# A change to a kernel

A Trainium2 kernel in raw Bass. Each change is traced through the code before it is run; then its result is given, and at the end why.

## The inputs

From the reference program:

~~~python
D_MODEL = 1024
BATCH = 1
SEQ = 512
DEPTH = 2
CTX_LEN = 256
GRID_W = 64
N_EVEN = (DEPTH + 1) // 2
N_ODD = DEPTH // 2
N_ADA = 9
D_FF = 2816
HY_WIDTH = 512
RG_WIDTH = 512
EV_IN = 3 * HY_WIDTH + 2 * RG_WIDTH
EV_MIX = HY_WIDTH + RG_WIDTH
HY_SHORT = 3
HY_EMB = 33
HY_BANDS = (HY_EMB - 1) // 2
HY_FILT_HIDDEN = 64
HY_TARGET = 1e-2
HY_DECAY_PCT_SHORT = 0.3
HY_DECAY_PCT_LONG = 1.5
HY_MAX_DECAY = math.log(HY_TARGET) / HY_DECAY_PCT_SHORT
HY_MIN_DECAY = math.log(HY_TARGET) / HY_DECAY_PCT_LONG
HY_SHIFT = 0.05
RG_CONV = 4
RG_PAD_L = 2
RG_PAD_R = 1
RG_BLOCKS = 8
RG_BLOCK_DIM = RG_WIDTH // RG_BLOCKS
RG_C = 8.0
MLA_HEADS = 16
MLA_Q_LORA = 768
MLA_KV_LORA = 256
MLA_NOPE = 64
MLA_ROPE = 32
MLA_V = 64
MLA_IN = MLA_Q_LORA + MLA_KV_LORA + MLA_ROPE
MLA_SCALE = (MLA_NOPE + MLA_ROPE) ** -0.5
ROPE_AXIS_PAIRS = MLA_ROPE // 4
ROPE_BASE = 10000.0
Q_BLOCK = 128
ALPHA = (2.0 * DEPTH) ** 0.25
BETA = (8.0 * DEPTH) ** -0.25
LN_EPS = 1e-6
RMS_EPS = 1e-6
~~~

The reference program's inputs, by name, type and shape:

~~~text
x: float32 [1, 512, 1024]
c: float32 [1, 1024]
ctx: float32 [1, 256, 1024]
c_ctx: float32 [1024]
ada_w: float32 [2, 1024, 9216]
ada_b: float32 [2, 9216]
ln_g: float32 [2, 3, 1024]
ln_b: float32 [2, 3, 1024]
ffn_w_in: float32 [2, 2, 1024, 5632]
ffn_w_out: float32 [2, 2, 2816, 1024]
ev_w_in: float32 [1, 1024, 2560]
ev_w_out: float32 [1, 1024, 1024]
hy_conv_w: float32 [1, 3, 1536]
hy_conv_b: float32 [1, 1536]
hy_filt_w1: float32 [1, 33, 64]
hy_filt_b1: float32 [1, 64]
hy_filt_w2: float32 [1, 64, 64]
hy_filt_b2: float32 [1, 64]
hy_filt_w3: float32 [1, 64, 1024]
hy_sin_freq: float32 [1, 2, 64]
hy_bias: float32 [1, 512]
rg_conv_w: float32 [1, 4, 512]
rg_conv_b: float32 [1, 512]
rg_a_w: float32 [1, 2, 8, 64, 64]
rg_a_b: float32 [1, 2, 512]
rg_x_w: float32 [1, 2, 8, 64, 64]
rg_x_b: float32 [1, 2, 512]
rg_lambda: float32 [1, 2, 512]
mla_w_in: float32 [1, 1024, 1056]
mla_q_norm: float32 [1, 768]
mla_kv_norm: float32 [1, 256]
mla_w_q_up: float32 [1, 768, 1536]
mla_w_kv_up: float32 [1, 256, 2048]
mla_w_out: float32 [1, 1024, 1024]
~~~

## The kernel

This version passes the check below. Parts that the changes do not touch are left out, as marked.

~~~python
import math
from contextlib import ExitStack
import numpy as np
import concourse.bass as bass
from concourse import mybir
P = 128
D = 1024
KC = D // P
LAT, CTX = 512, 256
TOK = LAT + CTX
SEGS = ((0, LAT), (LAT, CTX))
HALF = TOK // 2
# ... lines 13 to 16 left out
FI = FC // 2
# ... lines 18 to 27 left out
HC = HY // P
# ... lines 29 to 33 left out
TB = TOK // P
LB, CB_ = LAT // P, CTX // P
# ... lines 36 to 40 left out
MH = 16
NOPE, ROPE, VD = 64, 32, 64
QD = NOPE + ROPE
QL, KVL = 768, 256
QC_, KVC = QL // P, KVL // P
SCALE = QD ** -0.5
# ... lines 47 to 52 stand in the diff
def vec_rows():
    at = 0
    for name, rows in (("ada_b", NM), ("c", KC), ("c_ctx", KC), ("ln_g", DEPTH * 3 * KC), ("ln_b", DEPTH * 3 * KC),
                       ("hy_conv_w", 3 * 3 * HC), ("hy_conv_b", 3 * HC), ("hy_bias", HC), ("rg_conv_w", 4 * HC),
                       ("rg_conv_b", HC), ("rg_a_b", 2 * HC), ("rg_x_b", 2 * HC), ("rg_lambda", 2 * HC),
                       ("mla_q_norm", 6), ("mla_kv_norm", 2)):
        VEC[name] = (at, rows)
# ... lines 60 to 90 left out
VT = -(-VROWS // P)
def vec_pieces():
    pieces = []
    for name, (at, rows) in VEC.items():
        done = 0
# ... lines 96 to 101 left out
def build(nc, A, out):
    stack = ExitStack()
    def sem(name):
        return nc.alloc_semaphore(name)
    BASE = 16512
    free = [BASE]
    def sb(name, shape, dt=F32, at=None):
        size = 4 * int(np.prod(shape[1:]))
        if at is None:
            at = free[0]
            free[0] += -(-size // 32) * 32
        assert at + size <= 229344, (name, at + size - 229344)
        return nc.alloc_sbuf_tensor_at(name, list(shape), dt, offset=at)
    X = sb("X", [P, KC, TOK])
    h_at = free[0]
    HHI = sb("HHI", [P, KC, TOK], F32R)
    HLO = sb("HLO", [P, KC, TOK], F32R)
    SQ = sb("SQ", [P, KC, TOK], F32, at=h_at)
    RAW = [sb(f"RAW{s}", [P, 1024]) for s in range(2)]
    w_at = free[0]
    WHI = {s: sb(f"WHI{s}", [P, 2048], F32R) for s in "AB"}
    WLO = {s: sb(f"WLO{s}", [P, 2048], F32R) for s in "AB"}
    r1 = free[0]
    WHI["W"] = sb("WHIW", [P, 2048], F32R)
    WLO["W"] = sb("WLOW", [P, 2048], F32R)
    GM = {s: sb(f"GM{s}", [P, TOK]) for s in "AB"}
    GHI = {s: sb(f"GHI{s}", [P, TOK], F32R) for s in "AB"}
    GLO = {s: sb(f"GLO{s}", [P, TOK], F32R) for s in "AB"}
# ... lines 130 to 133 left out
    VECS = sb("VECS", [P, VT * P])
    MOD = sb("MOD", [P, NM, 2])
    NCOEF = DEPTH * 3
    CG = sb("CG", [P, NCOEF + 1, KC, 2])
    CB = sb("CB", [P, NCOEF + 1, KC, 2])
    AG = sb("AG", [P, NCOEF + 1, KC])
    AB = sb("AB", [P, NCOEF + 1, KC])
    GATE = sb("GATE", [P, DEPTH * 3, KC, 2])
    ID = sb("ID", [P, P])
    ONES = sb("ONES", [P, P])
    EPS = sb("EPS", [P, 1])
    ZERO = sb("ZERO", [P, 1])
# ... lines 146 to 148 left out
    r2 = free[0]
# ... lines 150 to 152 left out
    def region(start, end):
        at = [start]
        def place(name, shape, dt=F32):
            size = -(-4 * int(np.prod(shape[1:])) // 32) * 32
            t = sb(name, shape, dt, at=at[0])
            at[0] += size
            assert at[0] <= end, (name, at[0] - end)
            return t
        return place
# ... lines 162 to 165 left out
    place = region(r2 + 17408, TOP)
    TH_ = {n: [place(f"TH{n}{k}", [P, 2, HALF], F32R) for k in range(2)] for n in (1, 2)}
    TL_ = {n: [place(f"TL{n}{k}", [P, 2, HALF], F32R) for k in range(2)] for n in (1, 2)}
# ... lines 169 to 173 left out
    place = region(r1 + 34816, r1_end)
    TH_[3] = [place(f"TH3{k}", [P, 2, HALF], F32R) for k in range(2)]
    TL_[3].append(place("TL31", [P, 2, HALF], F32R))
    place = region(w_at, r1 + 16384)
# ... lines 178 to 184 left out
    place = region(h_at, h_at + 49152)
    FILT = place("FILT", [P, TB, 2, HY])
    FWDL = place("FWDL", [P, LB, LB, 2, P])
    FWDC = place("FWDC", [P, CB_, CB_, 2, P])
    place = region(r1 + 16384, r1_end)
    WINT = place("WINT", [P, TB, 2, HY])
    place = region(r2 + 17408, TOP)
# ... lines 192 to 195 left out
    place = region(r1, r1_end)
# ... lines 197 to 201 left out
    place = region(r2, TOP)
# ... lines 203 to 207 left out
    place = region(w_at, r1)
# ... lines 209 to 216 left out
    for n in range(2):
        place = region(h_at + 24576 * n, h_at + 24576 * n + 12288)
        SLAB.append(place(f"SLAB{n}", [P, 1024]))
        KFS.append(place(f"KFS{n}", [P, 2, HY]))
        TMP.append(place(f"TMP{n}", [P, HY]))
    place = region(r2, TOP)
# ... lines 223 to 254 stand in the diff
    place = region(r2 + 4096, TOP)
# ... lines 256 to 262 stand in the diff
    STAT = [place(f"STAT{z}", [P, 4]) for z in range(2)]
    OUT = sb("OUT", [P, LAT // P, D], F32, at=h_at)
    KF = nc.dram_tensor("filter_spectra", (LB + CB_, P, 2, HY), F32, kind="Internal").ap()
    PSALL = nc.alloc_psum_tensor("PSALL", [P, 8, 512], F32)
    PS = [PSALL[:, b, :] for b in range(8)]
# ... lines 268 to 275 left out
    hi_done, lo_done = sem("hi_done"), sem("lo_done")
    pe = {s: sem(f"pe_{s}") for s in "ABW"}
    silu = {s: sem(f"silu_{s}") for s in "AB"}
    mul = {s: sem(f"mul_{s}") for s in "AB"}
    ghi = {s: sem(f"ghi_{s}") for s in "AB"}
    glo = {s: sem(f"glo_{s}") for s in "AB"}
# ... lines 282 to 293 left out
    slab_in, kfs_in = [sem(f"slab_in{n}") for n in range(2)], [sem(f"kfs_in{n}") for n in range(2)]
    inv_in = [sem(f"inv_in{n}") for n in range(1 + LB)]
# ... lines 296 to 301 stand in the diff
    wq_main, wq_swap, wq_ok, wk_hi, wk_ok = (sem(n) for n in ("wq_main", "wq_swap", "wq_ok", "wk_hi", "wk_ok"))
    q_pe, k_pe, q_rot, q_hi, q_lo, k_ev, k_hi, k_lo = (
        sem(n) for n in ("q_pe", "k_pe", "q_rot", "q_hi", "q_lo", "k_ev", "k_hi", "k_lo"))
    s_pe, s_max, s_nb, s_exp, s_inv, s_norm, t_pe, pt_hi, pt_lo, av_pe, o_tmp, o_add = (
        sem(n) for n in ("s_pe", "s_max", "s_nb", "s_exp", "s_inv", "s_norm", "t_pe", "pt_hi", "pt_lo", "av_pe", "o_tmp", "o_add"))
    g_hi, g_lo, g_mix, g_pe, g_p1, g_add = (sem(f"seven_{n}") for n in ("hi", "lo", "mix", "pe", "p1", "add"))
    t_mix, t_hi, t_lo = (sem(f"t_{n}") for n in ("mix", "hi", "lo"))
# ... lines 309 to 317 left out
    plan = {}
    def stage(name, **steps):
        plan[name] = Counts(**count)
        for k, v in steps.items():
            count[k] += v
    def ffn_plan(name, S, ada=0):
        stage(name, ada=ada, q=6 * FI, A=S * FI, B=S * FI, W=KC * S * FI, evac=KC * S * FI, g=FI, gB=FI - 1 + S, gs=S * FI)
    def ln_plan(name, S):
        stage(name, ln=S, h=KC * S)
# ... lines 327 to 332 left out
    stage("ev_in", q=20, A=15, B=15, taken=40)
    stage("ev_out", q=8, A=6, B=3, W=3, evac=16)
    ln_plan("ln1", 2)
    ffn_plan("ffn1", 2, ada=N_ADA)
# ... lines 337 to 343 stand in the diff
    stage("final", ln=1)
    def raw_slot(q):
# ... lines 346 to 357 left out
    def gate_bank(s, v):
        return PS[6 + v][:, 0:LAT] if s == 0 else PS[6][:, CTX * v:CTX * v + CTX]
# ... lines 360 to 362 left out
        return PS[(6, 0)[n % 2] + v][:, :]
    def forward_slab(n):
# ... lines 365 to 377 stand in the diff
    MAIN = [((0, 0, QD, 0),), ((0, 0, NOPE, NOPE), (NOPE, 0, ROPE, 0))]
    SPL_N = 2 + 5 + 14 + 5
    CONVS = [("rg", n) for n in range(HC)] + [("hy", c) for n in range(HC) for c in (4 + n, 8 + n)] + [("hy", n) for n in range(HC)]
    CONV_END = []
    for n, (kind, c) in enumerate(CONVS):
        CONV_END.append((CONV_END[-1] if n else 0) + (4 if kind == "rg" else 4 if 8 <= c else 3))
# ... lines 384 to 394 left out
    def blocks_of(part):
        H = (HHI, HLO)[part]
        T = (TH_, TL_)[part]
# ... lines 398 to 414 left out
    def h_slot(name, a, m):
# ... lines 416 to 418 left out
        first = h + KC * a
# ... lines 420 to 429 left out
    def _(sp):
        rows = {}
        for name, src in (("ada_b", A["ada_b"].rearrange("l (r n) -> (l r) n", n=P)),
                          ("c", A["c"].rearrange("a (r n) -> (a r) n", n=P)),
                          ("c_ctx", A["c_ctx"].rearrange("(r n) -> r n", n=P)),
                          ("ln_g", A["ln_g"].rearrange("l j (r n) -> (l j r) n", n=P)),
                          ("ln_b", A["ln_b"].rearrange("l j (r n) -> (l j r) n", n=P)),
                          ("hy_conv_w", A["hy_conv_w"].rearrange("l j (r n) -> (l j r) n", n=P)),
# ... lines 438 to 447 left out
        for name, first, t, r, n in vec_pieces():
            sp.dma_start(VIN[r:r + n, t, :], rows[name][first:first + n, :]).then_inc(vin_in, 16)
        for n, src in enumerate((A["hy_filt_b1"][0], A["hy_filt_b2"][0], A["hy_sin_freq"][0, 0], A["hy_sin_freq"][0, 1])):
            sp.dma_start(FVEC[:, n:n + 1], src.rearrange("(p a) -> p a", a=1)).then_inc(flt_in, 16)
        for dst, src in ((FEATS, A["feats"]), (FW1, A["hy_filt_w1"][0]), (FW2, A["hy_filt_w2"][0]), (FW3, A["hy_filt_w3"][0])):
# ... lines 453 to 462 left out
        def ffn_load(w_in, w_out, slot, u, half, q, i=0):
            if not (isinstance(i, int) and q + 6 * i < 2):
                sp.wait_ge(lo_done, q - 1 + 6 * i)
            dst = RAW[raw_slot(q)][:, :]
            if slot == "W":
                src = w_out[bass.ds((2 * u + half) * P, P), :]
            else:
                src = w_in.rearrange("(k p) (c n) -> p k c n", p=P, n=P)[
                    :, :, bass.ds(half * FC + 2 * u + (slot == "B"), 1), :].squeeze(2)
                dst = dst.rearrange("p (k n) -> p k n", k=KC)
# ... lines 473 to 507 left out
        def proj_load(w, chunk, q):
            sp.wait_ge(lo_done, q - 1)
            sp.dma_start(RAW[raw_slot(q)][:, :].rearrange("p (k n) -> p k n", k=KC),
                         w.rearrange("(k p) (c n) -> p k c n", p=P, n=P)[:, :, chunk, :])\
                .then_inc(raw_in[raw_slot(q)], 16)
# ... lines 513 to 522 left out
        sp.wait_ge(lo_done, plan["ev_out"].q)
# ... lines 524 to 546 left out
        for m in range(2, KC):
            proj_load(A["ev_w_out"][0], m, plan["ev_out"].q + m)
# ... lines 549 to 554 stand in the diff
            w = min(P, w_in.shape[2] - at)
            sp.dma_start(RAW[raw_slot(q)][:, 0:KC * w].rearrange("p (k n) -> p k n", k=KC), w_in[:, :, at:at + w])\
                .then_inc(raw_in[raw_slot(q)], 16)
            if n == 1:
# ... lines 559 to 570 stand in the diff
            sp.dma_start(WRAW[h % 2][:, :, :], wq[:, :, h, :]).then_inc(wr_in[h % 2], 16)
        def key_load(i):
            if i >= 1:
# ... lines 574 to 590 stand in the diff
            sp.wait_ge(fin_cp, 2 * (t + 1))
            sp.dma_start(out[0, t * P:(t + 1) * P, :], OUT[:, t, :]).then_inc(out_in, 16)
        sp.wait_ge(out_in, 16 * (LAT // P))
    @block.gpsimd
    def _(pool):
        pool.memset(ID[:, :], 0.0).then_inc(const_ok, 1)
        pool.memset(ONES[:, :], 1.0).then_inc(const_ok, 1)
        pool.memset(EPS[:, :], LN_EPS).then_inc(const_ok, 1)
        pool.memset(SC[:, :, :], 0.0).then_inc(const_ok, 1)
        pool.memset(ZERO[:, :], 0.0).then_inc(const_ok, 1)
# ... lines 601 to 603 left out
        def ada_loads(l, n0, group, i=0):
# ... lines 605 to 657 left out
        def swap_parts(h, t):
            at = QD if h % 2 == 0 else ROPE
            src = WRAW[h % 2][:, :, NOPE:QD].rearrange("p k (a f j) -> p k a f j", a=2, f=2)
            dst = t[:, :, at:at + ROPE].rearrange("p k (a f j) -> p k a f j", a=2, f=2)
            return [(src[:, :, :, 1 - f, :], dst[:, :, :, f, :]) for f in range(2)]
        def weights_swapped(h):
            pool.wait_ge(wr_in[h % 2], 16 * (h // 2 + 1))
            if h >= 2:
                pool.wait_ge(q_pe, h - 1)
            for src, dst in swap_parts(h, WQH[h % 2]):
                same(dst, src).then_inc(wq_swap, 1)
        def weights_low(h):
            pool.wait_ge(wq_main, h + 1)
            pool.wait_ge(wq_swap, 2 * h + 2)
            hi, lo = WQH[h % 2], WQL[h % 2]
            parts = [(src, d, l) for (src, d), (_, l) in zip(swap_parts(h, hi), swap_parts(h, lo))]
            for src, at, n, to in MAIN[h % 2]:
                parts.append((WRAW[h % 2][:, :, src:src + n], hi[:, :, to:to + n], lo[:, :, to:to + n]))
            for src, d, l in parts:
                x = pool.tensor_tensor(l, src, d.bitcast(F32), ALU.subtract)
            x.then_inc(wq_ok, 1)
        def key_weights(i):
            pool.wait_ge(wk_in, 32 * (i + 1))
            if i >= 1:
                pool.wait_ge(k_pe, 2 * i)
# ... lines 683 to 685 left out
            pool.tensor_tensor(WKL[:, :, :], raw, WKH[:, :, :].bitcast(F32), ALU.subtract).then_inc(wk_ok, 1)
        def keys_low(h):
            rows = slice(NOPE * (h % 2), NOPE * (h % 2) + NOPE)
            pool.wait_ge(k_hi, h + 1)
            pool.tensor_tensor(KLO[h % 2][rows, :], K32[rows, :], KH[h % 2][rows, :].bitcast(F32),
                               ALU.subtract).then_inc(k_lo, 1)
        def queries(h):
# ... lines 693 to 695 left out
            same(QH[h % 2][:, :], QT[h % 2][:, :]).then_inc(q_hi, 1)
            pool.wait_ge(q_hi, h + 1)
            pool.tensor_tensor(QLO[h % 2][:, :], QT[h % 2][:, :], QH[h % 2][:, :].bitcast(F32),
                               ALU.subtract).then_inc(q_lo, 1)
# ... lines 700 to 714 stand in the diff
            pool.wait_ge(wk_ok, min(i + 2, PAIRS))
# ... lines 716 to 718 left out
            if more:
                weights_swapped(2 * i + 2)
# ... lines 721 to 736 left out
    def _(act):
        act.wait_ge(tr_taken, VT)
        lam = VEC["rg_lambda"][0]
        act.activation(SPL[:, 0, :], VECS[:, lam:lam + 2 * HC], ACT.Abs).then_inc(spl, 1)
# ... lines 741 to 763 left out
        def h_make(j, name, a, m):
            s = ORDER[LN_PARTS[name]][a]
            lo, n = SEGS[s]
            h32, free = h_slot(name, a, m)
            if free:
                act.wait_ge(h_lo, free)
            act.activation(h32, X[:, m, lo:lo + n], ACT.Identity, bias=CB[:, j, m, s:s + 1],
                           scale=CG[:, j, m, s:s + 1]).then_inc(ln_h32, 1)
            act.wait_ge(ln_h32, plan[name].h + KC * a + m + 1)
            act.activation(HHI[:, m, lo:lo + n], h32, ACT.Copy).then_inc(h_hi, 1)
        def split_hi(slot, half, q, i, wait_pe):
            act.wait_ge(raw_in[raw_slot(q)], raw_value(q, i))
            if wait_pe is not None:
                act.wait_ge(pe[slot], wait_pe)
            act.activation(WHI[slot][:, 1024 * half:1024 * half + 1024], RAW[raw_slot(q)][:, :],
                           ACT.Copy).then_inc(hi_done, 1)
        def ffn(name, S, ada, nxt):
            p = plan[name]
            used = {"A": (p.A, S), "B": (p.B, S), "W": (p.W, KC * S)}
            def free_value(slot, u):
                base, per = used[slot]
# ... lines 785 to 959 left out
        def layernorm(name, S, j, nxt):
# ... lines 961 to 965 left out
            def square(a, m):
                lo, n = SEGS[ORDER[S][a]]
                act.wait_ge(ln_cen, KC * (p.ln + a) + m + 1)
                act.activation(SQ[:, m, lo:lo + n], X[:, m, lo:lo + n], ACT.Square).then_inc(ln_sq, 1)
            def root(a):
                lo, n = SEGS[ORDER[S][a]]
                act.wait_ge(ln_var, p.ln + a + 1)
                act.activation(RSTD[:, lo:lo + n], stat_bank(name, ORDER[S][a]), ACT.Sqrt, bias=EPS[:, 0:1],
                               scale=1.0 / D).then_inc(ln_std, 1)
# ... lines 975 to 1003 left out
        def even_mixer():
# ... lines 1005 to 1011 left out
            def decays(n):
# ... lines 1013 to 1021 left out
                for s in range(2):
                    lo, w = GSEGS[s]
                    act.wait_ge(gate_pe, 2 * n + s + 1)
                    for v, (dst, bias) in enumerate(((RR, ab), (IG[n % 3], xb))):
                        act.activation(dst[:, lo:lo + w], gate_bank(s, v), ACT.Sigmoid,
                                       bias=VECS[:, bias + col:bias + col + 1]).then_inc(r_sig, 1)
# ... lines 1028 to 1032 left out
            def root(n):
                act.wait_ge(r_m, n + 1)
                act.activation(TH[n % 2][:, :], TH[n % 2][:, :], ACT.Sqrt).then_inc(r_sqrt, 1)
            pad = 0
            for u in range(10):
# ... lines 1038 to 1040 left out
                base = (p.A if slot == "A" else p.B) + 3 * (u // 2)
                dst = []
# ... lines 1043 to 1096 left out
        wide("ffn2", 0, "mla_in")
        layernorm("ln3", 2, 4, "mla_in")
# ... lines 1099 to 1153 stand in the diff
                act.wait_ge(wr_in[h % 2], 16 * (h // 2 + 1))
                if h >= 2:
                    act.wait_ge(q_pe, h - 1)
                for src, _, n, to in MAIN[h % 2]:
                    x = act.activation(WQH[h % 2][:, :, to:to + n], WRAW[h % 2][:, :, src:src + n], ACT.Copy)
                x.then_inc(wq_main, 1)
            def keys_take(i, piece):
                lo, n = SEGS[piece]
                act.wait_ge(k_pe, 2 * i + piece + 1)
                if i >= 1:
                    act.wait_ge(k_lo, 2 * i)
                act.activation(K32[:, lo:lo + n], PS[7][:, 0:n], ACT.Copy).then_inc(k_ev, 1)
            def keys_high(h):
# ... lines 1167 to 1170 left out
                act.activation(KH[h % 2][rows, :], K32[rows, :], ACT.Copy).then_inc(k_hi, 1)
# ... lines 1172 to 1177 left out
            def turned(g):
# ... lines 1179 to 1181 left out
                act.activation(PTH[(g // 2) % 2][:, :, P * (g % 2):P * (g % 2) + P], TR_, ACT.Copy).then_inc(pt_hi, 1)
            def out_low(e):
# ... lines 1184 to 1186 left out
                act.activation(TMPO[e % 2][:, :], PS[6][VD:P, CTX * (e % 2):CTX * (e % 2) + CTX], ACT.Copy).then_inc(o_tmp, 1)
            def heads_high(i):
# ... lines 1189 to 1199 stand in the diff
                    g = 8 * i + s
                    if s % 2 == 0 and g >= 6:
# ... lines 1202 to 1218 left out
                    elif s == 5:
                        act.wait_ge(q_pe, MH)
# ... lines 1221 to 1241 left out
    def _(dve):
# ... lines 1243 to 1278 left out
        def mod_take(n, t, bank=4):
# ... lines 1280 to 1286 left out
        def split_lo(slot, half, q, i):
            dve.wait_ge(hi_done, q + 1 + 6 * i)
            cols = slice(1024 * half, 1024 * half + 1024)
            dve.tensor_tensor(WLO[slot][:, cols], RAW[raw_slot(q)][:, :], WHI[slot][:, cols].bitcast(F32),
                              ALU.subtract).then_inc(lo_done, 1)
# ... lines 1292 to 1424 left out
        def ffn(name, S, j, ada, t0, then, nxt, tables=None):
# ... lines 1426 to 1497 left out
                dve.tensor_tensor(GM["B"][:, lo:lo + n], GM["B"][:, lo:lo + n],
                                  PS[4][:, 0:LAT] if s == 0 else PS[2][:, CTX:2 * CTX], ALU.mult).then_inc(mul["B"], 1)
                dve.wait_ge(mul["B"], p.gs + S * (FI - 1) + e + 1)
                dve.tensor_copy(GHI["B"][:, lo:lo + n], GM["B"][:, lo:lo + n]).then_inc(ghi["B"], 1)
                dve.wait_ge(ghi["B"], p.gB + FI + e)
                dve.tensor_tensor(GLO["B"][:, lo:lo + n], GM["B"][:, lo:lo + n], GHI["B"][:, lo:lo + n].bitcast(F32),
                                  ALU.subtract).then_inc(glo["B"], 1)
# ... lines 1505 to 1550 left out
                dve.tensor_tensor(GM[slot][:, HALF:TOK], PS[1 if slot == "A" else 4][:, 0:HALF], P1[:, :],
                                  ALU.add).then_inc(g_add, 1)
            def gate_first(slot, i):
                dve.wait_ge(g_pe, 5 * seven(name, slot, i) + 3)
                dve.tensor_tensor(GM[slot][:, 0:HALF], PS[2 if slot == "A" else 5][:, 0:HALF], P1[:, :],
                                  ALU.add).then_inc(g_add, 1)
# ... lines 1557 to 1561 left out
                dve.tensor_tensor(U3[:, :], PS[0 if slot == "A" else 3][:, 0:HALF], GM[slot][:, HALF:TOK],
                                  ALU.add).then_inc(g_add, 1)
# ... lines 1564 to 1567 left out
                dve.tensor_tensor(GM[slot][:, HALF:TOK], PS[1 if slot == "A" else 4][:, 0:HALF], GM[slot][:, HALF:TOK],
                                  ALU.add).then_inc(g_add, 1)
            def up_second(slot, i):
                v = seven(name, slot, i)
                dve.tensor_tensor(P1[:, :], PS[1 if slot == "A" else 4][:, 0:HALF], U3[:, :], ALU.add).then_inc(g_add, 1)
# ... lines 1573 to 1576 left out
                dve.tensor_tensor(U3[:, :], PS[2 if slot == "A" else 5][:, 0:HALF], U3[:, :], ALU.add).then_inc(g_add, 1)
# ... lines 1578 to 1583 left out
                dve.tensor_tensor(GM[slot][:, HALF:TOK], PS[0 if slot == "A" else 3][:, 0:HALF], GM[slot][:, HALF:TOK],
                                  ALU.add).then_inc(g_add, 1)
# ... lines 1586 to 1810 left out
                dve.tensor_tensor(GM["B"][:, lo:lo + n], GM["B"][:, lo:lo + n],
                                  PS[4][:, 0:LAT] if s == 0 else PS[2][:, CTX:2 * CTX], ALU.mult).then_inc(mul["B"], 1)
                dve.wait_ge(mul["B"], p.gs + 2 * last + e + 1)
                dve.tensor_copy(GHI["B"][:, lo:lo + n], GM["B"][:, lo:lo + n]).then_inc(ghi["B"], 1)
                dve.wait_ge(ghi["B"], p.gB + FI + e)
                dve.tensor_tensor(GLO["B"][:, lo:lo + n], GM["B"][:, lo:lo + n], GHI["B"][:, lo:lo + n].bitcast(F32),
                                  ALU.subtract).then_inc(glo["B"], 1)
# ... lines 1818 to 1996 left out
        def out_chunk(name, S, j, s, m, count):
            lo, w = SEGS[s]
            k, half, slot = 3 * (m // 2 % 2), m % 2, ("ABAW" if S == 2 else "ABAB")[m // 2]
            base = plan[name].A if slot == "A" else plan[name].B if slot == "B" else plan[name].W
# ... lines 2001 to 2039 left out
        wide("ffn2", 3, 0, 0, "ln3", "mla_in")
        ln_end("ln3", 2)
        def odd_mixer():
# ... lines 2043 to 2097 stand in the diff
                    dve.wait_ge(q_lo, h - 1)
                dve.tensor_tensor(QT[h % 2][:, :], PS[7][:, :], ROT[h % 2][:, :], ALU.mult).then_inc(q_rot, 1)
            def turned(g):
                dve.wait_ge(pt_hi, g + 1)
                at = slice(P * (g % 2), P * (g % 2) + P)
                dve.tensor_tensor(PTL[(g // 2) % 2][:, :, at], TR_, PTH[(g // 2) % 2][:, :, at].bitcast(F32),
                                  ALU.subtract).then_inc(pt_lo, 1)
            def out_sum(e):
                h = e // 2
                rows, cols = slice(VD * (h % 2), VD * (h % 2) + VD), slice(CTX * (e % 2), CTX * (e % 2) + CTX)
                dve.wait_ge(o_tmp, e + 1)
# ... lines 2109 to 2114 stand in the diff
                    g = 8 * i + s
                    st = STAT[g % 2]
# ... lines 2117 to 2157 left out
    def _(te):
# ... lines 2159 to 2188 left out
        def ada_columns(n, bank=4):
# ... lines 2190 to 2208 left out
        def spectra(n):
            k, b = FREQ[n]
            T, blocks, t0 = (FWDL, LB, 0) if k == 0 else (FWDC, CB_, LB)
# ... lines 2212 to 2221 left out
        first, second = range(ADA_RING), range(ADA_RING, KC)
# ... lines 2223 to 2247 left out
        def product(out, parts, k_of, x_hi, x_lo, wait=None):
            ks = len(parts)
            for k, (w_hi, w_lo) in enumerate(parts):
                if wait is not None:
                    wait(k)
                te.matmul(out, w_hi, x_hi(k), start=(k == 0), stop=False)
                te.matmul(out, w_hi, x_lo(k), start=False, stop=False)
                x = te.matmul(out, w_lo, x_hi(k), start=False, stop=(k == ks - 1))
            return x
        def sums(name, S, a, evicted, ms=None):
            s = ORDER[S][a]
            lo, n = SEGS[s]
            count, done = adds(name, a)
# ... lines 2261 to 2554 left out
        def unit_product(name, slot, lo_at, half, s, order, wait=None, heads=None):
            lo, width = SEGS[s]
# ... lines 2557 to 2683 left out
        def odd_mixer():
# ... lines 2685 to 2718 stand in the diff
                    te.wait_ge(wq_ok, h + 1)
# ... lines 2720 to 2722 left out
                for k in range(2 * third, 2 * third + 2):
                    te.matmul(PS[7][:, :], WQH[z][:, k, :], QNH[:, k, :], start=(k == 0), stop=False)
                    te.matmul(PS[7][:, :], WQH[z][:, k, :], QNL[:, k, :], start=False, stop=False)
                    x = te.matmul(PS[7][:, :], WQL[z][:, k, :], QNH[:, k, :], start=False, stop=(k == QC_ - 1))
                if third == 2:
                    x.then_inc(q_pe, 1)
            def key_part(i, piece):
# ... lines 2730 to 2736 left out
                product(PS[7][:, 0:n], [(WKH[:, k, :], WKL[:, k, :]) for k in range(KVC)], None,
                        lambda k: KVH[:, k, lo:lo + n], lambda k: KVL_[:, k, lo:lo + n]).then_inc(k_pe, 1)
            def scores(g):
# ... lines 2740 to 2746 left out
                tok = slice(P * t, P * t + P)
# ... lines 2748 to 2758 left out
            def outputs(e, n):
# ... lines 2760 to 2766 left out
                out = PS[6][:, CTX * (e % 2):CTX * (e % 2) + CTX]
                part = (PTH, PTL)[n][e % 2]
                for t in range(TB):
                    x = te.matmul(out, VALL[:, h // 2, h % 2, t, :, :].rearrange("p a n -> p (a n)"), part[:, t, :],
# ... lines 2771 to 2787 stand in the diff
                    if s in (0, 1):
# ... lines 2789 to 2837 left out
~~~

## The check

Each version is built for the chip and then run in the instruction-level simulator with its race detector on. The run must end, and the outputs must be finite and agree with the reference within bounds. A version can fail by a data race, a semaphore race, a deadlock, NaN or inf, wrong values, a read of memory that it has not written, or a refusal by the build. The simulator fills memory that was never written with NaN and refuses most reads of bytes that still belong to an earlier tile.

## Change 1, to the kernel above

~~~diff
--- before.py
+++ after.py
@@ -47,6 +47,7 @@
 GRID_W = 64
 QT_ = LAT // P
 ADA_RING = 4
+SQ_RING = 4
 ADA_FIRST = 3
 COEF_FIRST = 5
 VEC = {}
@@ -223,32 +224,34 @@
     ROT = [place(f"ROT{z}", [P, LAT]) for z in range(2)]
     KRT = place("KRT", [P, TOK])
     KR2 = place("KR2", [P, LAT])
-    QC = place("QC", [P, QC_, LAT])
+    VRAW = place("VRAW", [P, KVC, MH * VD])
+    WVL = sb("WVL", [P, KVC, MH * VD], F32R, at=r2 + 9216)
     KV = place("KV", [P, KVC, TOK])
-    SQQ = place("SQQ", [P, QC_, LAT])
     QRS = place("QRS", [P, LAT])
     KRS = place("KRS", [P, TOK])
+    SQQ = place("SQQ", [P, SQ_RING, LAT])
     place = region(r1, r1_end)
     QNH, QNL = (place(f"QN{n}", [P, QC_, LAT], F32R) for n in "HL")
     KVH, KVL_ = (place(f"KVN{n}", [P, KVC, TOK], F32R) for n in "HL")
     QH = [place(f"QH{z}", [P, LAT], F32R) for z in range(2)]
     QLO = [place(f"QL{z}", [P, LAT], F32R) for z in range(2)]
-    place = region(w_at, r1)
-    VRAW = place("VRAW", [P, KVC, MH * VD])
-    WVH, WVL = (place(f"WV{n}", [P, KVC, MH * VD], F32R) for n in "HL")
+    WVH = sb("WVH", [P, KVC, MH * VD], F32R, at=w_at)
     PAIRS = MH // 2
     VALL = sb("VALL", [P, PAIRS, 2, TB, 2, VD], F32R, at=h_at)
     OHI = [sb(f"OHI{i}", [P, LAT], F32R, at=h_at + 6144 * i) for i in range(PAIRS)]
     OLO = [sb(f"OLO{i}", [P, LAT], F32R, at=h_at + 6144 * i + 2048) for i in range(PAIRS)]
-    place = region(w_at, w_at + 8192)
-    WQH = [place(f"WQH{z}", [P, QC_, P], F32R) for z in range(2)]
+    WQH, WQL = [], []
+    place = region(w_at - 8192, w_at)
+    for t, name in ((WQH, "WQH0"), (WQL, "WQL0")):
+        t.append(place(name, [P, QC_, P], F32R))
     WKH, WKL = (place(f"WK{n}", [P, KVC, P], F32R) for n in "HL")
+    place = region(w_at + 16384, w_at + 24576)
+    for t, name in ((WQH, "WQH1"), (WQL, "WQL1")):
+        t.append(place(name, [P, QC_, P], F32R))
+    QT = [None, place("QT1", [P, LAT])]
     place = region(w_at + 8192, w_at + 16384)
     KH = [place(f"KH{z}", [P, TOK], F32R) for z in range(2)]
     TMPO = [place(f"TMPO{z}", [VD, CTX]) for z in range(2)]
-    place = region(w_at + 16384, w_at + 24576)
-    WQL = [place(f"WQL{z}", [P, QC_, P], F32R) for z in range(2)]
-    QT = [place("QT0", [P, LAT])]
     place = region(w_at + 24576, r1)
     KLO = [place(f"KL{z}", [P, TOK], F32R) for z in range(2)]
     O32 = [place("O320", [P, LAT])] + [sb(f"O32{i}", [P, LAT], F32, at=h_at + 6144 * (i - 1) + 4096) for i in range(1, PAIRS)]
@@ -256,7 +259,7 @@
     PTH = [place(f"PTH{z}", [P, TB, 2 * P], F32R) for z in range(2)]
     PTL = [place(f"PTL{z}", [P, TB, 2 * P], F32R) for z in range(2)]
     PR = [place(f"PR{z}", [P, TOK]) for z in range(2)]
-    QT.append(place("QT1", [P, LAT]))
+    QT[0] = place("QT0", [P, LAT])
     WRAW = [place(f"WRAW{z}", [P, QC_, QD]) for z in range(2)]
     WKRAW = place("WKRAW", [P, KVC, 2, NOPE])
     K32 = place("K32", [P, TOK])
@@ -296,6 +299,7 @@
     df_pe, df_y, inv_pe, y_hy, hy_t = (sem(n) for n in ("df_pe", "df_y", "inv_pe", "y_hy", "hy_t"))
     m_taken, mr_sq, mr_pe, mr_std, mr_rs, mr_n, mr_hi, mr_lo = (
         sem(f"m_{n}") for n in ("taken", "rms_sq", "rms_pe", "rms_std", "rms_rs", "rms_n", "rms_hi", "rms_lo"))
+    qc_hi, qc_lo, rot_s = (sem(n) for n in ("qc_hi", "qc_lo", "rot_scaled"))
     rot_in, v_in, v_hi, v_lo, v_pe, v_th, v_tl, kr, krp = (
         sem(n) for n in ("rot_in", "v_in", "v_hi", "v_lo", "v_pe", "v_th", "v_tl", "kr", "krp"))
     wr_in, wk_in = [sem(f"wr_in{z}") for z in range(2)], sem("wk_in")
@@ -337,7 +341,7 @@
     ln_plan("ln2", 2)
     ffn_plan("ffn2", 2)
     ln_plan("ln3", 2)
-    stage("mla_in", q=9, A=3 + 2 + 2, B=2 + 2)
+    stage("mla_in", q=9, A=3 + 2, B=2 + 2, W=2)
     stage("mla_out", q=8, A=4, B=4, evac=8)
     ln_plan("ln4", 1)
     ffn_plan("ffn3", 1)
@@ -365,13 +369,15 @@
         return RAW[n] if n < 2 else SLAB[n % 2]
     FREQ = [(1, b) for b in range(CB_)] + [(0, b) for b in range(LB)]
     MLA_HALF = [0, 2, 3, 5, 7]
+    MLA_UNITS = {2: ("W", 0, 2, 0), 3: ("A", 3, 5, 3), 4: ("B", 2, 4, 0)}
     def KR_PARTS(raw, t):
         src = raw[:, 0:KC * ROPE].rearrange("p (k n) -> p k n", k=KC)
         dst = t[:, 0:KC * 2 * ROPE].rearrange("p (k n) -> p k n", k=KC)
         halves = lambda x: x.rearrange("p k (a f j) -> p k a f j", a=2, f=2)
         return [(src, dst[:, :, 0:ROPE])] + [(halves(src)[:, :, :, 1 - f, :], halves(dst[:, :, ROPE:2 * ROPE])[:, :, :, f, :])
                                              for f in range(2)]
-    RMS = [(KV, KVC, 0, LAT, KRS, KVL), (KV, KVC, LAT, CTX, KRS, KVL), (QC, QC_, 0, LAT, QRS, QL)]
+    RMS = [(KV, KVC, 0, LAT, KRS, KVL), (KV, KVC, LAT, CTX, KRS, KVL)]
+    V_BANKS = (2, 3, 4, 5)
     def SC_(s):
         return PSALL[:, 2 * (s % 2):2 * (s % 2) + 2, :].rearrange("p b n -> p (b n)")[:, 0:TOK]
     TR_ = PSALL[:, 4:6, :].rearrange("p b n -> p (b n)")[:, 0:TOK].rearrange("p (t n) -> p t n", t=TB)
@@ -549,6 +555,8 @@
         wide("ffn1", A["ffn_w_in"][0, 1], A["ffn_w_out"][0, 1])
         wide("ffn2", A["ffn_w_in"][1, 0], A["ffn_w_out"][1, 0])
         w_in = A["mla_w_in"][0].rearrange("(k p) n -> p k n", p=P)
+        wq = A["mla_w_q_up"][0].rearrange("(k p) (h n) -> p k h n", p=P, h=MH)
+        wkv = A["mla_w_kv_up"][0].rearrange("(k p) (h t n) -> p k h t n", p=P, h=MH, t=2)
         for n, at in enumerate(MLA_COLS):
             q = plan["mla_in"].q + n
             sp.wait_ge(lo_done, q - 1)
@@ -559,12 +567,8 @@
                 sp.wait_ge(evac, plan["ln2"].evac)
                 for z in range(2):
                     sp.dma_start(ROT[z][:, :], A["rope"][z]).then_inc(rot_in, 16)
-        wq = A["mla_w_q_up"][0].rearrange("(k p) (h n) -> p k h n", p=P, h=MH)
-        wkv = A["mla_w_kv_up"][0].rearrange("(k p) (h t n) -> p k h t n", p=P, h=MH, t=2)
-        sp.wait_ge(pe["A"], plan["mla_out"].A)
-        sp.wait_ge(pe["B"], plan["mla_out"].B)
-        for k in range(KVC):
-            sp.dma_start(VRAW[:, k, :].rearrange("p (h n) -> p h n", h=MH), wkv[:, k, :, 1, :]).then_inc(v_in, 16)
+                for k in range(KVC):
+                    sp.dma_start(VRAW[:, k, :].rearrange("p (h n) -> p h n", h=MH), wkv[:, k, :, 1, :]).then_inc(v_in, 16)
         def query_load(h):
             if h >= 2:
                 sp.wait_ge(wq_ok, h - 1)
@@ -574,17 +578,17 @@
                 sp.wait_ge(wk_ok, i)
             for k in range(KVC):
                 sp.dma_start(WKRAW[:, k, :, :], wkv[:, k, 2 * i:2 * i + 2, 0, :]).then_inc(wk_in, 16)
-        sp.wait_ge(v_pe, 2 * TB)
+        sp.wait_ge(pe["W"], plan["mla_in"].W)
         key_load(0)
         query_load(0)
         query_load(1)
-        for m in range(2):
-            proj_load(A["mla_w_out"][0], m, plan["mla_out"].q + m)
         for i in range(1, PAIRS):
             key_load(i)
             query_load(2 * i)
             query_load(2 * i + 1)
-        for m in range(2, KC):
+        sp.wait_ge(q_pe, MH - 1)
+        sp.wait_ge(k_pe, 2 * PAIRS)
+        for m in range(KC):
             proj_load(A["mla_w_out"][0], m, plan["mla_out"].q + m)
         ffn("ffn3", A["ffn_w_in"][1, 1], A["ffn_w_out"][1, 1])
         for t in range(LAT // P):
@@ -700,15 +704,15 @@
         def heads_low(i):
             pool.wait_ge(och_hi, i + 1)
             pool.tensor_tensor(OLO[i][:, :], O32[i][:, :], OHI[i][:, :].bitcast(F32), ALU.subtract).then_inc(och_lo, 1)
-        pool.wait_ge(v_tl, 2 * TB)
-        pool.wait_ge(kr, 3)
+        pool.wait_ge(lo_done, plan["mla_in"].q + 9)
         key_weights(0)
         weights_swapped(0)
         weights_low(0)
+        pool.wait_ge(pe["A"], plan["mla_in"].A + 5)
+        weights_swapped(1)
+        weights_low(1)
         keys_low(0)
         queries(0)
-        weights_swapped(1)
-        weights_low(1)
         key_weights(1)
         for i in range(PAIRS):
             more = i + 1 < PAIRS
@@ -1099,55 +1103,62 @@
         def odd_mixer():
             p = plan["mla_in"]
             def in_split(u):
-                slot = "AB"[u % 2]
-                base = (p.A, p.B)[u % 2]
-                before = [0, 0, 3, 2, 5][u]
+                slot, free, _, _ = MLA_UNITS[u]
                 for half in range(2):
-                    split_hi(slot, half, p.q + MLA_HALF[u] + half, 0, base + before)
-            for u in range(5):
-                slot, b = "AB"[u % 2], 3 * (u % 2)
-                if u + 2 < 5:
-                    in_split(u + 2)
-                if u == 1:
-                    act.wait_ge(pe["B"], p.B + 2)
-                    act.activation(KRT[NOPE:QD, LAT:TOK], PS[5][0:ROPE, 0:CTX], ACT.Copy).then_inc(m_taken, 1)
-                    continue
-                for s in range(2 if u == 0 else 1):
-                    lo, n = SEGS[s]
-                    for half in range(2):
-                        src = PS[b + half][:, 0:LAT] if s == 0 else PS[b + 2][:, CTX * half:CTX * half + CTX]
-                        group = {0: (half + 1, 3), 2: (4 + half, 0), 3: (3 + half, 0), 4: (6 + half, 0)}[u][s]
-                        act.wait_ge(pe[slot], (p.A, p.B)[u % 2] + group)
-                        dst = KV[:, half, lo:lo + n] if u == 0 else QC[:, 2 * (u - 2) + half, :]
-                        act.activation(dst, src, ACT.Copy).then_inc(m_taken, 1)
-            for e, (T, chunks, lo, n, rs, width) in enumerate(RMS):
-                act.wait_ge(m_taken, 5 if e < 2 else 11)
-                if e:
-                    act.wait_ge(mr_pe, e)
-                for c in range(chunks):
-                    act.activation(SQQ[:, c, 0:n], T[:, c, lo:lo + n], ACT.Square).then_inc(mr_sq, 1)
-                act.wait_ge(mr_pe, e + 1)
+                    split_hi(slot, half, p.q + MLA_HALF[u] + half, 0, {"A": p.A, "B": p.B, "W": p.W}[slot] + free)
+            def square(n, src, width):
+                if n >= SQ_RING:
+                    act.wait_ge(mr_pe, n - SQ_RING + 1)
+                act.activation(SQQ[:, n % SQ_RING, 0:width], src, ACT.Square).then_inc(mr_sq, 1)
+            def root(e, rs, lo, n, width, last):
+                act.wait_ge(mr_pe, last)
                 act.activation(rs[:, lo:lo + n], PS[6 + e % 2][:, 0:n], ACT.Sqrt, bias=EPS[:, 0:1], scale=1.0 / width)\
                     .then_inc(mr_std, 1)
-            act.wait_ge(v_in, 16 * KVC)
-            act.activation(WVH[:, :, :], VRAW[:, :, :], ACT.Copy).then_inc(v_hi, 1)
-            for e, (T, chunks, lo, n, rs, width) in enumerate(RMS[:2]):
-                for c in range(chunks):
-                    act.wait_ge(mr_n, e * KVC + c + 1)
-                    act.activation(KVH[:, c, lo:lo + n], T[:, c, lo:lo + n], ACT.Copy).then_inc(mr_hi, 1)
-            for t in range(2 * TB):
-                if 0 <= t - 2 < QC_:
-                    act.wait_ge(mr_n, 2 * KVC + t - 1)
-                    act.activation(QNH[:, t - 2, :], QC[:, t - 2, :], ACT.Copy).then_inc(mr_hi, 1)
+            qn = VEC["mla_q_norm"][0]
+            def queries_in(u):
+                slot, _, done, b = MLA_UNITS[u]
+                act.wait_ge(pe[slot], {"A": p.A, "B": p.B, "W": p.W}[slot] + done)
+                for half in range(2):
+                    c = 2 * (u - 2) + half
+                    act.activation(QNH[:, c, :], PS[b + half][:, :], ACT.Identity, bias=ZERO[:, 0:1],
+                                   scale=VECS[:, qn + c:qn + c + 1]).then_inc(qc_hi, 1)
+                for half in range(2):
+                    square(2 * KVC + 2 * (u - 2) + half, PS[b + half][:, :], LAT)
+            def values(t):
                 act.wait_ge(v_pe, t + 1)
                 act.activation(VALL[:, 4 * (t % 2):4 * (t % 2) + 4, :, t // 2, 0, :],
-                               PS[t % 4][:, :].rearrange("p (i z n) -> p i z n", i=4, z=2), ACT.Copy).then_inc(v_th, 1)
+                               PS[V_BANKS[t % 4]][:, :].rearrange("p (i z n) -> p i z n", i=4, z=2), ACT.Copy).then_inc(v_th, 1)
+            in_split(2)
+            act.wait_ge(pe["A"], p.A + 3)
+            for s in range(2):
+                lo, n = SEGS[s]
+                for half in range(2):
+                    src = PS[half][:, 0:LAT] if s == 0 else PS[2][:, CTX * half:CTX * half + CTX]
+                    act.activation(KV[:, half, lo:lo + n], src, ACT.Copy).then_inc(m_taken, 1)
+            in_split(3)
+            for e, (T, chunks, lo, n, rs, width) in enumerate(RMS):
+                act.wait_ge(m_taken, 2 * e + 2)
+                for c in range(chunks):
+                    square(KVC * e + c, T[:, c, lo:lo + n], n)
+            act.wait_ge(pe["B"], p.B + 2)
+            act.activation(KRT[NOPE:QD, LAT:TOK], PS[5][0:ROPE, 0:CTX], ACT.Copy).then_inc(m_taken, 1)
+            in_split(4)
+            queries_in(2)
+            for e, (T, chunks, lo, n, rs, width) in enumerate(RMS):
+                root(e, rs, lo, n, width, KVC * (e + 1))
             act.wait_ge(kr, 1)
             act.wait_ge(m_taken, 5)
             for to in (0, ROPE, QD):
                 act.activation(KRT[to:to + ROPE, :], KRT[NOPE:QD, :], ACT.Copy).then_inc(krp, 1)
+            for e, (T, chunks, lo, n, rs, width) in enumerate(RMS):
+                for c in range(chunks):
+                    act.wait_ge(mr_n, e * KVC + c + 1)
+                    act.activation(KVH[:, c, lo:lo + n], T[:, c, lo:lo + n], ACT.Copy).then_inc(mr_hi, 1)
+            queries_in(3)
+            act.wait_ge(v_in, 16 * KVC)
+            act.activation(WVH[:, :, :], VRAW[:, :, :], ACT.Copy).then_inc(v_hi, 1)
+            queries_in(4)
             act.wait_ge(krp, 5)
-            act.wait_ge(v_pe, 2 * TB)
             act.activation(KH[0][NOPE:P, :], KRT[NOPE:P, :], ACT.Copy).then_inc(krp, 1)
             act.activation(KH[1][0:NOPE, :], KRT[0:NOPE, :], ACT.Copy).then_inc(krp, 1)
             def weights_main(h):
@@ -1189,11 +1200,22 @@
                 act.wait_ge(o_add, 4 * i + 4)
                 act.activation(OHI[i][:, :], O32[i][:, :], ACT.Copy).then_inc(och_hi, 1)
             b = plan["mla_out"]
+            values(0)
+            values(1)
+            root(2, QRS, 0, LAT, QL, 2 * KVC + QC_)
+            values(2)
+            act.wait_ge(lo_done, p.q + 9)
             weights_main(0)
+            values(3)
+            values(4)
+            weights_main(1)
+            values(5)
             keys_take(0, 0)
+            values(6)
             keys_take(0, 1)
             keys_high(0)
-            weights_main(1)
+            for t in range(7, 2 * TB):
+                values(t)
             for i in range(PAIRS):
                 more = i + 1 < PAIRS
                 for s in range(8):
@@ -2043,55 +2065,60 @@
             p = plan["mla_in"]
             def in_split(u):
                 for half in range(2):
-                    split_lo("AB"[u % 2], half, p.q + MLA_HALF[u] + half, 0)
+                    split_lo(MLA_UNITS[u][0], half, p.q + MLA_HALF[u] + half, 0)
             in_split(2)
             residual("ln3", 2, 4)
+            in_split(3)
             dve.wait_ge(rot_in, 32)
             dve.wait_ge(pe["B"], p.B + 1)
             dve.tensor_tensor(KRT[NOPE:QD, 0:LAT], PS[3][0:ROPE, :], ROT[1][0:ROPE, :], ALU.mult).then_inc(krp, 1)
             dve.tensor_tensor(KR2[NOPE:QD, :], PS[3][ROPE:2 * ROPE, :], ROT[1][ROPE:2 * ROPE, :], ALU.mult).then_inc(krp, 1)
-            in_split(3)
-            in_split(4)
             dve.wait_ge(krp, 2)
             dve.tensor_tensor(KRT[NOPE:QD, 0:LAT], KRT[NOPE:QD, 0:LAT], KR2[NOPE:QD, :], ALU.add).then_inc(kr, 1)
+            in_split(4)
             qn, kvn = VEC["mla_q_norm"][0], VEC["mla_kv_norm"][0]
-            def rms_scale(e):
-                T, chunks, lo, n, rs, width = RMS[e]
+            def rms_scale(e, rs, lo, n):
                 dve.wait_ge(mr_std, e + 1)
                 dve.reciprocal(rs[:, lo:lo + n], rs[:, lo:lo + n]).then_inc(mr_rs, 1)
                 dve.wait_ge(mr_rs, e + 1)
-            def rms_norm(e, c):
-                T, chunks, lo, n, rs, width = RMS[e]
-                g = VECS[:, (kvn if e < 2 else qn) + c:(kvn if e < 2 else qn) + c + 1]
-                dve.scalar_tensor_tensor(T[:, c, lo:lo + n], T[:, c, lo:lo + n], g, rs[:, lo:lo + n],
-                                         ALU.mult, ALU.mult).then_inc(mr_n, 1)
-            def rms_low(e, c):
-                T, chunks, lo, n, rs, width = RMS[e]
-                dve.wait_ge(mr_hi, e * KVC + c + 1)
-                dst, hi = (KVL_[:, c, lo:lo + n], KVH[:, c, lo:lo + n]) if e < 2 else (QNL[:, c, :], QNH[:, c, :])
-                dve.tensor_tensor(dst, T[:, c, lo:lo + n], hi.bitcast(F32), ALU.subtract).then_inc(mr_lo, 1)
-            for e in range(2):
-                rms_scale(e)
-                for c in range(KVC):
-                    rms_norm(e, c)
+            def queries_in(u):
+                b = MLA_UNITS[u][3]
+                for half in range(2):
+                    c = 2 * (u - 2) + half
+                    dve.wait_ge(qc_hi, c + 1)
+                    dve.scalar_tensor_tensor(QNL[:, c, :], PS[b + half][:, :], VECS[:, qn + c:qn + c + 1],
+                                             QNH[:, c, :].bitcast(F32), ALU.mult, ALU.subtract).then_inc(qc_lo, 1)
+            def values(t):
+                v = VALL[:, 4 * (t % 2):4 * (t % 2) + 4, :, t // 2, :, :]
+                dve.wait_ge(v_th, t + 1)
+                dve.tensor_tensor(v[:, :, :, 1, :], PS[V_BANKS[t % 4]][:, :].rearrange("p (i z n) -> p i z n", i=4, z=2),
+                                  v[:, :, :, 0, :].bitcast(F32), ALU.subtract).then_inc(v_tl, 1)
+            queries_in(2)
+            for e, (T, chunks, lo, n, rs, width) in enumerate(RMS):
+                rms_scale(e, rs, lo, n)
+                for c in range(chunks):
+                    dve.scalar_tensor_tensor(T[:, c, lo:lo + n], T[:, c, lo:lo + n], VECS[:, kvn + c:kvn + c + 1],
+                                             rs[:, lo:lo + n], ALU.mult, ALU.mult).then_inc(mr_n, 1)
+            for e, (T, chunks, lo, n, rs, width) in enumerate(RMS):
+                for c in range(chunks):
+                    dve.wait_ge(mr_hi, e * KVC + c + 1)
+                    dve.tensor_tensor(KVL_[:, c, lo:lo + n], T[:, c, lo:lo + n], KVH[:, c, lo:lo + n].bitcast(F32),
+                                      ALU.subtract).then_inc(mr_lo, 1)
+            queries_in(3)
             dve.wait_ge(v_hi, 1)
             dve.tensor_tensor(WVL[:, :, :], VRAW[:, :, :], WVH[:, :, :].bitcast(F32), ALU.subtract).then_inc(v_lo, 1)
-            for e in range(2):
-                for c in range(KVC):
-                    rms_low(e, c)
-            rms_scale(2)
-            for t in range(2 * TB):
-                if t < QC_:
-                    rms_norm(2, t)
-                if 0 <= t - 3 < QC_:
-                    rms_low(2, t - 3)
-                v = VALL[:, 4 * (t % 2):4 * (t % 2) + 4, :, t // 2, :, :]
-                dve.wait_ge(v_th, t + 1)
-                dve.tensor_tensor(v[:, :, :, 1, :], PS[t % 4][:, :].rearrange("p (i z n) -> p i z n", i=4, z=2),
-                                  v[:, :, :, 0, :].bitcast(F32), ALU.subtract).then_inc(v_tl, 1)
+            queries_in(4)
             for z, rows in enumerate((slice(NOPE, P), slice(0, NOPE))):
                 dve.wait_ge(krp, 6 + z)
                 dve.tensor_tensor(KLO[z][rows, :], KRT[rows, :], KH[z][rows, :].bitcast(F32), ALU.subtract).then_inc(kr, 1)
+            values(0)
+            values(1)
+            rms_scale(2, QRS, 0, LAT)
+            for z in range(2):
+                dve.tensor_tensor(ROT[z][:, :], ROT[z][:, :], QRS[:, :], ALU.mult).then_inc(rot_s, 1)
+            for t in range(2, 8):
+                values(t)
+            dve.wait_ge(rot_s, 2)
             def rotate(h):
                 dve.wait_ge(q_pe, h + 1)
                 if h >= 2:
@@ -2109,6 +2136,8 @@
                 dve.tensor_tensor(O32[h // 2][rows, cols], PS[6][0:VD, cols], TMPO[e % 2][:, :], ALU.add).then_inc(o_add, 1)
             b = plan["mla_out"]
             rotate(0)
+            for t in range(8, 2 * TB):
+                values(t)
             for i in range(PAIRS):
                 more = i + 1 < PAIRS
                 for s in range(8):
@@ -2685,34 +2714,46 @@
             p = plan["mla_in"]
             kk = list(range(KC))
             first_pair("mla_in", 2, "ln3", {"A": p.q, "B": p.q + 2}, {"A": 2 * P, "B": 2 * ROPE}, {"A": 3, "B": 2})
-            free = [0, 0, 4, 5, 7]
-            for u in range(2, 5):
-                slot, b = "AB"[u % 2], 3 * (u % 2)
+            def squares(first, last, bank, n, chunks, at):
+                for e in range(first, last):
+                    te.wait_ge(mr_sq, e + 1)
+                    te.matmul(PS[bank][:, 0:n], ONES[:, :], SQQ[:, e % SQ_RING, 0:n], start=(e == at),
+                              stop=(e == at + chunks - 1)).then_inc(mr_pe, 1)
+            def queries_in(u):
+                slot, _, _, b = MLA_UNITS[u]
                 w = [t[slot][:, :].rearrange("p (s k n) -> p s k n", k=KC, s=2) for t in (WHI, WLO)]
-                te.wait_ge(m_taken, free[u])
-                if u == 3:
-                    te.wait_ge(krp, 2)
                 for half in range(2):
                     te.wait_ge(lo_done, p.q + MLA_HALF[u] + half + 1)
                     product(PS[b + half][:, 0:LAT], [(w[0][:, half, k, :], w[1][:, half, k, :]) for k in kk], None,
                             lambda k: HHI[:, k, 0:LAT], lambda k: HLO[:, k, 0:LAT]).then_inc(pe[slot], 1)
-            done = 0
-            for e, (T, chunks, lo, n, rs, width) in enumerate(RMS):
-                if e == 2:
-                    te.wait_ge(mr_std, 1)
-                for c in range(chunks):
-                    done += 1
-                    te.wait_ge(mr_sq, done)
-                    x = te.matmul(PS[6 + e % 2][:, 0:n], ONES[:, :], SQQ[:, c, 0:n], start=(c == 0), stop=(c == chunks - 1))
-                x.then_inc(mr_pe, 1)
-            te.wait_ge(v_lo, 1)
-            te.wait_ge(mr_lo, 2 * KVC)
-            for t in range(2 * TB):
+            te.wait_ge(m_taken, 4)
+            queries_in(2)
+            squares(0, KVC, 6, LAT, KVC, 0)
+            squares(KVC, 2 * KVC, 7, CTX, KVC, KVC)
+            te.wait_ge(krp, 2)
+            queries_in(3)
+            te.wait_ge(mr_std, 1)
+            squares(2 * KVC, 2 * KVC + 2, 6, LAT, QC_, 2 * KVC)
+            te.wait_ge(qc_lo, 2)
+            queries_in(4)
+            squares(2 * KVC + 2, 2 * KVC + 4, 6, LAT, QC_, 2 * KVC)
+            def values(t):
                 tok, cols = slice(P * (t // 2), P * (t // 2) + P), slice(512 * (t % 2), 512 * (t % 2) + 512)
                 if t >= 4:
                     te.wait_ge(v_tl, t - 3)
-                product(PS[t % 4][:, :], [(KVH[:, k, tok], KVL_[:, k, tok]) for k in range(KVC)], None,
+                elif t in (1, 2):
+                    te.wait_ge(qc_lo, t + 2)
+                elif t == 3:
+                    te.wait_ge(m_taken, 5)
+                product(PS[V_BANKS[t % 4]][:, :], [(KVH[:, k, tok], KVL_[:, k, tok]) for k in range(KVC)], None,
                         lambda k: WVH[:, k, cols], lambda k: WVL[:, k, cols]).then_inc(v_pe, 1)
+            te.wait_ge(v_lo, 1)
+            te.wait_ge(mr_lo, 2 * KVC)
+            values(0)
+            values(1)
+            squares(2 * KVC + 4, 2 * KVC + 6, 6, LAT, QC_, 2 * KVC)
+            for t in range(2, 6):
+                values(t)
             def query_part(h, third):
                 z = h % 2
                 if third == 0:
@@ -2771,17 +2812,24 @@
                                   start=(n == 0 and t == 0), stop=(n == 1 and t == TB - 1))
                 if n:
                     x.then_inc(av_pe, 1)
-            te.wait_ge(kr, 3)
-            te.wait_ge(mr_lo, 2 * KVC + QC_)
+            te.wait_ge(mr_std, 2)
             key_part(0, 0)
+            values(6)
             key_part(0, 1)
+            values(7)
+            te.wait_ge(qc_lo, QC_)
             for third in range(3):
                 query_part(0, third)
+            for t in range(8, 2 * TB):
+                values(t)
             query_part(1, 0)
+            te.wait_ge(kr, 3)
             for i in range(PAIRS):
                 more = i + 1 < PAIRS
                 for s in range(8):
                     g = 8 * i + s
+                    if g == 1:
+                        te.wait_ge(v_tl, 2 * TB)
                     scores(g)
                     if g >= 2:
                         turn(g - 2)
~~~

### Trace

1. Hunks in order.
   - `SQ_RING = 4`.
   - Placement: VRAW and WVL share r2+9216, SQQ becomes a ring, WVH goes to w_at, WQH0/WQL0/WKH/WKL go into the 8192 bytes before w_at (RAW), WQH1/WQL1/QT1 go to w_at+16384, QT0 goes to the r2 area.
   - Semaphores qc_hi, qc_lo and rot_s. The plan gets A=5, B=4, W=2. MLA_UNITS and V_BANKS (2,3,4,5) are new.
   - SP: VRAW is loaded at n == 1, key and query loads come earlier, mla_w_out loads come later.
   - Pool: start waits change.
   - ACT, DVE, PE: the query latent is split straight from PSUM, its rstd is folded into ROT, and value products interleave with the first keys and queries.

2. r2 bytes. ROT 0-4096, KRT to 7168, KR2 to 9216, VRAW to 17408, KV to 23552, QRS to 25600, KRS to 28672, SQQ (4×2048) to 36864. The later view has PTH 4096-16384, PTL to 28672, PR to 34816, QT0 to 36864, WRAW to 41472, WKRAW to 42496, K32 to 45568. The early WRAW and WKRAW loads start exactly where SQQ ends. QT0 is SQQ slot 3 (squares 3 and 7); rotate(0) waits `q_pe`, which PE raises after all ten square matmuls, and the Trainium skill's TensorE page says matmuls complete in program order. What ffn2 or ln3 keeps at r2+9216 is in left-out lines. ROT already lands in r2 at the same `evac` wait.

3. Does WVL over VRAW destroy data? `WVL = VRAW - WVH` has identical element addresses, follows `v_hi`, and fp32 `tensor_tensor` has no two-port mode. No later read of VRAW is printed.

4. W slot against QNH. WHIW/WLOW span r1 to r1+16384; QNH spans r1 to r1+12288 and QNL continues to r1+24576. ACT `queries_in(2)` waits pe["W"] at p.W+2, when both unit-2 products have finished; DVE follows through qc_hi. Closed.

5. RAW reuse. RAW is 2×4096 bytes; 3072+3072+1024+1024 = 8192 fits exactly. ACT `weights_main(0)` and pool `key_weights(0)` both follow lo_done ≥ p.q+9, so all nine raw pieces are split. Going back, SP waits q_pe ≥ 15 (head 14, the last even one) and k_pe ≥ 16 before `proj_load`. Both kinds of reader are covered.

6. Other weight areas. WVH over WHI A: ACT passed pe A+5. WQH1/WQL1 over WLO A: pool waits pe A+5, and ACT has it from `queries_in(3)`. KH over WHI B and KLO over WLO B: both follow `queries_in(4)`, pe B+4. QT1 now lies in WLO A columns 1536-2047. Its last reader is head 15. ACT's `s == 5` branch waits `q_pe, MH`; its surrounding split lines are left out, while scores of head 15 begin at g = 60, one step earlier. No printed line shows a conflict.

7. SQQ ring. Squares 0-3 run freely; square 4 waits mr_pe 1, square 6 waits 3, square 9 waits 6. PE raises mr_pe per matmul: 2 after bank 6, 4 after bank 7, 6 after unit 3, 8 after unit 4, 10 after values(1). Roots wait 2, 4 and 10. PE reuses bank 6 only after `mr_std, 1`; key_part uses bank 7 after `mr_std, 2`. No cycle.

8. PSUM writes. Unit 2 (banks 0,1) follows m_taken 4. Unit 3 (3,4) follows krp 2. Unit 4 (0,1) follows qc_lo 2 and mr_sq 6, so both readers are finished. Values: bank 2 after m_taken 4, bank 3 after qc_lo 3, bank 4 after qc_lo 4, with mr_sq 8 already awaited, bank 5 after m_taken 5; t ≥ 4 waits v_tl t-3. scores(0) on banks 0-1 follows qc_lo 6 and mr_sq 10; g = 1 waits v_tl 12. Every overwrite is ordered.

9. Do ACT and DVE read one bank together? After qc_hi for c = 0, DVE reads PS[0] for QNL. ACT goes on to c = 1 and then squares PS[0], with no wait on qc_lo. These two reads are unordered. The PSUM page says that a ScalarE read with a VectorE read on one bank and quadrant collides on silicon. The check names a data race; two reads change no bytes, so no value depends on their order in a byte-level detector. Whether the simulator counts read-read bank sharing is not shown. The exposure stays open.

10. Deadlock walk. PE: unit 2, squares 0-3, unit 3 (needs DVE krp 2 after in_split(3)), squares 4-5, unit 4 (needs ACT and DVE in_split(4), before their queries_in(2)), squares 6-7, values 0 and 1, squares 8-9, values 2-5. ACT reaches values(0) after krp 5, from DVE's 2 plus its own 3. values(4) needs v_tl 1; DVE supplies it before rms_scale(2). keys_take(0,0) needs k_pe 1, after PE values(5). PE key_part(0,1) and values(7) follow ACT's keys_take(0,0) and values(6). DVE rotate(0) follows values(7); PE issues query 0 before values 8-11, whose v_tl 5 to 8 are already reachable. Pool's weights_low(1) needs wq_main 2, after ACT values(4), independent of pool's later work. The order progresses to the last value, t = 11.

11. VALL covers all 49152 bytes of HHI/HLO. Its first write follows v_pe 1, after unit 4's last read. KRT is replaced by PTH only after kr 3; WVL only after the v_tl 12 wait preceding `turn(0)`.

12. Arithmetic. QNH = PS·g, QNL = PS·g − QNH; rstd is one value per token and multiplies both ROT tables after the key rotation has read `ROT[1]` (DVE has awaited `krp` 2; rot_s 2 is awaited before rotate(0)). The up-projection and rotation are linear, so the scale carries through. ZERO is memset. The DVE op has one PSUM tensor input; legal.

13. The riskiest new access is the paired PSUM reading of step 9, ordered against writers by qc_lo and mr_sq but not between the readers. Next comes the early VRAW load, whose prior owner is not printed. All writes, counts and waits traced agree, so a pass is the likelier forecast, with a bank conflict as the main alternative.

Verdict before the run: it passes the check (chance of passing: 60 in 100).

### Result

The version failed with a data race.

~~~text
PsumBankConflict: PSUM bank conflict (core 0): Activation READ(PSALL) and the earlier DVE READ(PSALL) both use PSUM bank 0, partitions 0-31, and nothing orders them: the earlier instruction is DVE instruction #2521 and engine Activation is only synchronized with DVE instructions through #2515.
Prior Instruction I-8179 : DVE TensorScalarPtr wait:S[qc_hi]>=1 out=[dt.float32r@QNL_174_set:[[3072, 128], [1, 512]]] in=[dt.float32@PSALL_set:[[4096, 128], [1, 512]], dt.float32@VECS_70_set+352:[[384, 128], [1, 1]], dt.float32@QNH_173_set:[[3072, 128], [1, 512]]] op0=AluOpType.mult reverse0=False op1=AluOpType.subtract reverse1=False apply_transpose=False is_tensor_scalar_addr=False is_scalar_tensor_tensor=True is_tensor_tensor_scan=False negate_second_output=False  update:S[qc_lo]++1
Current Instruction I-3562 : ACT Activation wait:S[m_rms_pe]>=1 out=[dt.float32@SQQ_172_set:[[2048, 128], [1, 512]]] in=[dt.float32@PSALL_set:[[4096, 128], [1, 512]], 0, 1, 0] func=ActivationFunctionType.Square  update:S[m_rms_sq]++1
~~~

## Trying a fix

Step 9 found this fault: ACT's `square` read of `PS[0]`, I-3562, waits only `m_rms_pe`, while DVE #2521 reads bank 0 for `QNL`; ACT is synchronized through #2515. Each square needs `qc_lo` at its chunk's count; units 3 and 4 share the slip.

~~~diff
--- before.py
+++ after.py
@@ -1124,4 +1124,5 @@
                                    scale=VECS[:, qn + c:qn + c + 1]).then_inc(qc_hi, 1)
                 for half in range(2):
+                    act.wait_ge(qc_lo, 2 * (u - 2) + half + 1)
                     square(2 * KVC + 2 * (u - 2) + half, PS[b + half][:, :], LAT)
             def values(t):
~~~

The `qc_lo` counts 1 to 6 put every ACT square behind the DVE read of its bank, in all three units. DVE's matching `queries_in` needs only `qc_hi` and work that ACT has already issued, so no cycle appears. Value banks are already handed over by `v_th`. The main risk is a second fault hidden later, in the early key and query overlap or the left-out waits. Chance of passing: 76 in 100.

The patched version passed the check.

The pass bears out that the `qc_lo` waits remove the reported conflict and add no deadlock; the patched version was not run on a chip. The patch cures the fault and keeps the change, giving up only the freedom of a latent square to run before or during DVE's read of its bank. By the printed waits, a wait on `mr_sq` in DVE's `queries_in`, with each square moved up behind its copy, would also do.

## Why change 1 failed

The deciding rule comes from the message, and the Trainium skill's PSUM page agrees: two engines' unordered reads of one bank and quadrant conflict. Before the change only ACT read the query latent in these banks, copying it to `QC`, and DVE worked on the latent from SBUF.

A chip would be harmed whenever the reads overlap: that page measured ScalarE read with VectorE read raising the collision error, and colliding reads mostly returning wrong data. This kernel on a chip: not run.

The trace in hindsight. Step 9 reached the right lines and the right pair, then excused it: "two reads change no bytes, so no value depends on their order in a byte-level detector". That was assumed. The PSUM page that the step itself cites includes ScalarE read with VectorE read and reports wrong data in colliding readers. So values can depend on the overlap, and the step should have closed as a fault.

Step 8's orderings protect the banks against later writers only; they say nothing about reader against reader. Step 13 then ranked an access left unordered below a pass because writes and counts agreed. The pass of the patched version, which differs only in the added wait, fits the ring waits of step 7 and the deadlock walk of step 10. One detail of step 10 has no printed wait behind it: PE's `values(7)` waits `v_tl` 4, which does not need ACT's `values(6)`.

To carry over. When a change makes two engines access one PSUM bank, as here where ScalarE and VectorE both read a result that one engine formerly copied out to SBUF, list every access of each bank on both engines. For each pair across the engines that shares a 32-partition quadrant, find a wait or a chain of waits that orders it, reads against reads included.
